# A change to a kernel

A Trainium2 kernel in raw Bass. Each change is traced through the code before it is run; then its result is given, and at the end why.

## The inputs

From the reference program:

~~~python
D_MODEL = 1024
BATCH = 1
SEQ = 512
DEPTH = 1
RET_HEADS = 4
RET_DK = 256
RET_DV = 512
RET_QK = RET_HEADS * RET_DK
RET_V = RET_HEADS * RET_DV
RET_CHUNK = 128
ROPE_BASE = 10000.0
LRU_WIDTH = 1536
LRU_BLOCKS = 8
LRU_BLOCK = LRU_WIDTH // LRU_BLOCKS
CONV_WIDTH = 4
LRU_C = 8.0
N_GROUPS = 4
EXPERTS_PER_GROUP = 8
N_EXPERTS = N_GROUPS * EXPERTS_PER_GROUP
TOP_K = 2
D_EXPERT = 512
MOE_ROWS = 128
IN_WIDTHS = (RET_QK, RET_QK, RET_V, RET_V, LRU_WIDTH, LRU_WIDTH, 2 * D_MODEL)
LN_EPS = 1e-5
DEEPNORM_ALPHA = (2.0 * DEPTH) ** 0.25
DEEPNORM_BETA = (8.0 * DEPTH) ** -0.25
kernel_name = 'hybrid_retention_rglru_hmoe_deepnorm'
~~~

The reference program's inputs, by name, type and shape:

~~~text
x: float32 [1, 512, 1024]
w_in: float32 [1, 1024, 11264]
b_merge: float32 [1, 2048]
conv_w: float32 [1, 4, 1536]
conv_b: float32 [1, 1536]
w_rg_r: float32 [1, 8, 192, 192]
b_rg_r: float32 [1, 1536]
w_rg_i: float32 [1, 8, 192, 192]
b_rg_i: float32 [1, 1536]
lru_lambda: float32 [1, 1536]
w_ret_o: float32 [1, 2048, 1024]
w_lru_o: float32 [1, 1536, 1024]
w_out: float32 [1, 1024, 1024]
ln1_g: float32 [1, 1024]
ln1_b: float32 [1, 1024]
w_group: float32 [1, 1024, 4]
b_group: float32 [1, 4]
w_exp_router: float32 [1, 1024, 32]
b_exp_router: float32 [1, 32]
w_e_gate: float32 [1, 32, 1024, 512]
w_e_up: float32 [1, 32, 1024, 512]
w_e_down: float32 [1, 32, 512, 1024]
ln2_g: float32 [1, 1024]
ln2_b: float32 [1, 1024]
~~~

## The kernel

This version passes the check below. Parts that the changes do not touch are left out, as marked.

~~~python
from contextlib import ExitStack
import numpy as np
import concourse.bass as bass
from concourse import mybir
F32 = mybir.dt.float32
F32R = mybir.dt.float32r
BF16 = mybir.dt.bfloat16
I32, U32 = mybir.dt.int32, mybir.dt.uint32
ALU = mybir.AluOpType
ACT = mybir.ActivationFunctionType
AX = mybir.AxisListType.X
ds = bass.ds
P = 128
TOKENS, D = 512, 1024
TT = TOKENS // P
KD = D // P
HEADS, DK, DV = 4, 256, 512
WIDTH, BLOCK = 1536, 192
WT = WIDTH // P
GROUPS, PER_GROUP, EXPERTS, FE = 4, 8, 32, 512
OFF_Q, OFF_K, OFF_V = 0, HEADS * DK, 2 * HEADS * DK
OFF_G = OFF_V + HEADS * DV
OFF_U = OFF_G + HEADS * DV
OFF_GATE = OFF_U + WIDTH
# ... lines 25 to 27 left out
ROWS = 64
# ... lines 29 to 33 left out
NEAR = 4
# ... lines 35 to 38 left out
V_CONV_W, V_CONV_B, V_BR, V_BI, V_LAM, V_MERGE, V_ROWS = 0, 48, 60, 72, 84, 96, 112
RING = 4
U_LRU = 0
U_GREC = U_LRU + 24
# ... lines 43 to 57 left out
class Unit:
    def __init__(self, base, j=0, i=0, per=0, ring=RING):
        assert per % ring == 0
        self.at = (base, i, per, ring)
        self.n = base + j + per * i
        self.j = j
        self.slot = (base + j) % ring
        self.fill = (base + j) // ring + (per // ring) * i + 1
    def ahead(self, d):
        base, i, per, ring = self.at
        return Unit(base, self.j + d, i, per, ring)
# ... lines 69 to 81 left out
def layer(nc, io, out):
    ctx = ExitStack()
    with ctx:
# ... lines 85 to 90 left out
        bank = ctx.enter_context(nc.psum_tensor("bank", [P, 8, 512], F32))
        xt_hi, xt_lo = at("xt_hi", 0, [P, KD, TOKENS], F32R), at("xt_lo", 16, [P, KD, TOKENS], F32R)
        raw = at("raw", 32, [P, RING, 1024])
        w_hi, w_lo = at("w_hi", 48, [P, RING, 1024], F32R), at("w_lo", 64, [P, RING, 1024], F32R)
        merge = at("merge", 80, [P, KD, TOKENS])
        x_rows = at("x_rows", 144, [P, TT, D])
        vec_rows = at("vec_rows", 160, [P, P])
# ... lines 98 to 146 left out
        def small(name, cols, dt=F32, size=4):
            t = at(name, c[0], [P, cols], dt)
            c[0] += (cols * size + 31) // 32 * 32 / 1024
            return t
        ident = small("ident", P)
        vec = small("vec", V_ROWS)
# ... lines 153 to 194 left out
        hi_done, split_done, units_done = sem("hi_done"), sem("split_done"), sem("units_done")
        vec_in, x_in, vec_turned, vec_ready = sem("vec_in"), [sem(f"x_in{t}") for t in range(TT)], sem("vec_turned"), sem("vec_ready")
        ident_ok, xt_turned, xt_hi_ok, xt_split = sem("ident_ok"), sem("xt_turned"), sem("xt_hi_ok"), sem("xt_split")
# ... lines 198 to 200 left out
        gelu_ok, gates_ok, tanh_ok, decay_ok, sqrt_ok, tail_ok, conv_read, lru_split = sem("gelu_ok"), sem("gates_ok"), sem("tanh_ok"), sem("decay_ok"), sem("sqrt_ok"), sem("tail_ok"), sem("conv_read"), sem("lru_split")
# ... lines 202 to 221 left out
        m_done = sem("m_done")
        xg_in, xe_turned, xe_ok = sem("xg_in"), sem("xe_turned"), sem("xe_ok")
        m_silu, h_ok, h_turned, ht_ok = sem("m_silu"), sem("h_ok"), sem("h_turned"), sem("ht_ok")
        pick_ok, yhi_ok, ylo_ok, z_made, z_added = sem("pick_ok"), sem("yhi_ok"), sem("ylo_ok"), sem("z_made"), sem("z_added")
        ovf_in, cur_w_ok, marks = sem("ovf_in"), sem("cur_w_ok"), sem("marks")
        pe_marks, x_idx_set = sem("pe_marks"), sem("x_idx_set")
        ln2_in = sem("ln2_in")
        f_mean, f_squares, f_std, f_ok, stored = (sem(n) for n in ("f_mean", "f_squares", "f_std", "f_ok", "stored"))
        eps_set, z_redone = sem("eps_set"), sem("z_redone")
        x2_hi_ok, x2_split = sem("x2_hi_ok"), sem("x2_split")
        w_in = io["w_in"][0].rearrange("(k p) n -> p k n", p=P)
        w_lru = io["w_lru_o"][0].rearrange("(k p) n -> p k n", p=P)
        w_ret = io["w_ret_o"][0].rearrange("(k p) n -> p k n", p=P)
        w_out = io["w_out"][0].rearrange("(k p) n -> k p n", p=P)
        w_gate = io["w_e_gate"][0].rearrange("e (a p b) n -> p e a (b n)", p=P, b=NEAR)
        w_up = io["w_e_up"][0].rearrange("e (a p b) n -> p e a (b n)", p=P, b=NEAR)
        w_down = io["w_e_down"][0].rearrange("e (h p b) n -> p e h (b n)", p=P, b=2)
        x_view = io["x"][0].rearrange("(t p) d -> t p d", p=P)
        out_view = out[0].rearrange("(t p) d -> t p d", p=P)
        def row(v):
            return v.rearrange("a n -> (a n)").partition_broadcast(P)
        block = ctx.enter_context(nc.Block())
        @block.sync
        def _(sp):
            def load(u, dst_cols, src, k):
                sp.wait_ge(split_done, u.n + 1)
                dst = raw[:, u.slot, 0:dst_cols].rearrange("p (k n) -> p k n", k=k)
# ... lines 249 to 257 stand in the diff
                for g, w in enumerate((io["w_rg_r"][0], io["w_rg_i"][0])):
                    a = w[ds(2 * s, 1)].rearrange("a i o -> (a i) o")
                    b = w[ds(2 * s + 1, 1)].rearrange("a i o -> (a i) o")
                    for rows, part, block in ((slice(0, P), 0, a[0:128]), (slice(0, 64), 2, a[128:192])):
                        for dst, src in [(0, slice(0, BLOCK))] if g == 0 else [(BLOCK, slice(P, BLOCK)), (BLOCK + 64, slice(0, P))]:
                            sp.dma_start(rg_raw[rows, part, dst:dst + src.stop - src.start], block[:, src]).then_inc(rg_in, 16)
                    for rows, part, block in ((slice(64, P), 2, b[0:64]), (slice(0, P), 1, b[64:192])):
                        for dst, src in [(BLOCK, slice(0, BLOCK))] if g == 0 else [(0, slice(64, BLOCK)), (P, slice(0, 64))]:
                            sp.dma_start(rg_raw[rows, part, dst:dst + src.stop - src.start], block[:, src]).then_inc(rg_in, 16)
            with sp.Fori(0, 2) as i:
                for half in range(2):
                    s = 2 * i + half
                    for j in range(3):
                        if half == 0 and j == 0:
                            with sp.If(i > 0):
                                load_cols(Unit(U_LRU, 0, i, 12), s * 384 + OFF_U)
                        else:
                            load_cols(Unit(U_LRU, 6 * half + j, i, 12), s * 384 + (OFF_U + P * j))
                    for j in range(3):
                        if j == 2:
                            load_gates(s)
                        load_cols(Unit(U_LRU, 6 * half + 3 + j, i, 12), s * 384 + (OFF_GATE + P * j))
            for k in range(KD):
                load_cols(Unit(U_GREC, k), OFF_MERGE + D + P * k)
            with sp.Fori(0, 4) as i:
                for cc in range(2):
                    for part_k in range(2):
                        load(Unit(U_LO, 2 * cc + part_k, i, 4), 768, w_lru[:, 6 * part_k:6 * part_k + 6, ds(i * 256 + cc * P, P)], 6)
            def load_qk(h, u):
                for j in range(4):
                    load_cols(u.ahead(j), h * DK + (OFF_Q + P * j if j < 2 else OFF_K + P * (j - 2)))
            def load_vg(h, u):
# ... lines 290 to 292 left out
                for j in range(4):
                    load_cols(u.ahead(4 + j), h * DV + (OFF_G + P * j))
# ... lines 295 to 304 left out
            for a in range(KD // NEAR):
                ks, rows_a = slice(NEAR * a, NEAR * a + NEAR), slice(P * NEAR * a, P * NEAR * (a + 1))
                sp.dma_start(w_rt_v[:, ks, 0:GROUPS], io["w_group"][0][rows_a].rearrange("(p b) n -> p b n", b=NEAR)).then_inc(router_in, 16)
                sp.dma_start(w_rt_v[:, ks, GROUPS:36], io["w_exp_router"][0][rows_a].rearrange("(p b) n -> p b n", b=NEAR)).then_inc(router_in, 16)
# ... lines 309 to 316 left out
            for k in range(KD):
                load_cols(Unit(U_GRET, k), OFF_MERGE + P * k)
            load_ret(HEADS - 1, Unit(U_RET3))
            for k in range(KD):
                u = Unit(U_OUT, k)
                sp.wait_ge(split_done, u.n + 1)
                sp.dma_start(raw[:, u.slot, :], w_out[k]).then_inc(loaded[u.slot], 16)
            def load_x2(t):
                sp.wait_ge(units_done, U_RET3 + t + 1 + RING)
# ... lines 326 to 374 left out
                with sp.Fori(0, MAX_OVERFLOW) as j:
                    with sp.If(n_over > j):
                        e = sp.value_load(ovf_row[0:1, ds(j + 16, 1)], min_val=0, max_val=EXPERTS - 1)
                        sp.wait_ge(m_done, 6 * j + M_END)
                        for half in range(2):
                            for x, w in enumerate((w_gate, w_up)):
                                sp.dma_start(m_raw[2 * half + x][:, :].rearrange("p (k n) -> p k n", k=1),
                                             expert(w, e, half, half + 1)).then_inc(ovf_in, 16)
                        for half in range(2):
                            sp.dma_start(m_raw[4 + half][:, :].rearrange("p (k n) -> p k n", k=1),
                                         expert(w_down, e, half, half + 1)).then_inc(ovf_in, 16)
            for t in range(TT):
                if t < TT - 1:
                    sp.wait_ge(f_ok, 2 * t + 2)
                    sp.dma_start(out_view[t], x2[:, t, :]).then_inc(stored, 16)
                else:
                    for half in range(2):
                        sp.wait_ge(f_ok, 2 * t + half + 1)
                        cols = slice(512 * half, 512 * half + 512)
                        sp.dma_start(out_view[t][:, cols], x2[:, t, cols]).then_inc(stored, 16)
            sp.wait_ge(stored, 16 * (TT + 1))
        @block.gpsimd
        def _(pool):
            steps = Steps(pool, pool_steps)
            pool.memset(ident[:, :], 0.0).then_inc(ident_ok, 1)
            pool.wait_ge(ident_ok, 1)
            pool.affine_select(out=ident[:, :], in_=ident[:, :], compare_op=ALU.not_equal, fill=1.0, base=0,
# ... lines 402 to 408 stand in the diff
            for k in range(KD):
                pool.wait_ge(gret_ok, k + 1)
                steps(pool.tensor_tensor(acc[:, k, :], acc[:, k, :], g_ret[:, k, :], ALU.mult))
                steps.wait()
                pool.tensor_tensor(acc[:, k, :], acc[:, k, :], merge[:, k, :], ALU.add).then_inc(acc_ok, 1)
            pool.wait_ge(proj_ok, 2 * TT)
            pool.iota(iota_g[:, :], pattern=[[1, 4]], base=-4, channel_multiplier=0, allow_small_or_imprecise_dtypes=True)
            pool.iota(iota_e[:, :], pattern=[[1, 8]], base=-8, channel_multiplier=0, allow_small_or_imprecise_dtypes=True)
            pool.iota(part[:, :], pattern=[[1, 1]], base=0, channel_multiplier=1, allow_small_or_imprecise_dtypes=True)
            pool.iota(over_c[:, :], pattern=[[1, OVER]], base=EXPERTS, channel_multiplier=0, allow_small_or_imprecise_dtypes=True)
            pool.iota(iota_r[:, :], pattern=[[1, ROWS]], base=0, channel_multiplier=0, allow_small_or_imprecise_dtypes=True)
            pool.iota(val_f[:, :], pattern=[[0, 2], [P, TT]], base=-NO_ROW, channel_multiplier=1, allow_small_or_imprecise_dtypes=True)
            pool.iota(val[:, :], pattern=[[0, 2], [P, TT]], base=0, channel_multiplier=1)
            pool.iota(iota_t[:, :], pattern=[[1, TOKENS]], base=0, channel_multiplier=0, allow_small_or_imprecise_dtypes=True)
            pool.memset(ones_bf[:, :], 1.0).then_inc(pads_ok, 1)
            pool.wait_ge(pads_ok, 1)
            pool.affine_select(out=tri_bf[:, :], in_=ones_bf[:, :], compare_op=ALU.is_gt, fill=0.0, base=0,
                               pattern=[[1, P]], channel_multiplier=-1).then_inc(consts_ok, 1)
            last_x = pool.to_reg(TOKENS - 1)
            def gather_rows(idx):
                pool.indirect_dma_start(xg[0:ROWS, :], None, x2_dram, bass.IndirectOffsetOnAxis(ap=idx, axis=0),
                                        bounds_check=last_x, oob_is_err=False).then_inc(xg_in, 16)
            pool.wait_ge(x2_stored, 16 * TT)
            pool.wait_ge(first_idx, 1)
            pool.wait_ge(xe_turned, 1)
            pool.memset(xg[0:ROWS, :], 0.0).then_inc(xg_clear, 1)
            pool.wait_ge(xg_clear, 1)
# ... lines 436 to 448 left out
                pool.wait_ge(z_made, 4 * LAST)
                with pool.Fori(0, MAX_OVERFLOW) as j:
                    with pool.If(n_over > j):
                        col = pool.value_load(ovf_row[0:1, ds(j, 1)], min_val=0, max_val=LIST_COLS - 1)
                        pool.wait_ge(xe_turned, j + EXPERTS)
                        pool.wait_ge(xg_in, 16 * j + 16 * (EXPERTS - 1))
                        pool.tensor_copy(x_idx[0:ROWS, :], lists[0:ROWS, ds(col, 1)]).then_inc(x_idx_set, 1)
                        pool.wait_ge(x_idx_set, j + 1)
                        pool.sem_inc(idx_ok, 1)
                        gather_rows(x_idx[0:ROWS, :])
        @block.scalar
        def _(act):
            def copy(dst, src):
                return act.activation(dst, src, ACT.Copy)
            def split_hi(u):
                act.wait_ge(loaded[u.slot], 16 * u.fill)
                act.wait_ge(units_done, u.n + 1)
                copy(w_hi[:, u.slot, :], raw[:, u.slot, :]).then_inc(hi_done, 1)
            def done(u):
                act.wait_ge(units_done, u.n + 1 + RING)
            act.sem_inc(tanh_ok, 3)
            act.sem_inc(sqrt_ok, 3)
            act.sem_inc(decay_ok, 3)
            vectors = [("conv_w", V_CONV_W, 48), ("conv_b", V_CONV_B, 12), ("b_rg_r", V_BR, 12),
                       ("b_rg_i", V_BI, 12), ("lru_lambda", V_LAM, 12), ("b_merge", V_MERGE, 16)]
            for name, r, n in vectors:
                src = io[name][0]
# ... lines 476 to 484 stand in the diff
            act.activation(cur[:, 12:24], cur[:, 0:12], ACT.Exp, scale=-1.0).then_inc(lam_e, 1)
            def tail_gates(s, b):
                def gate(dst, g, j, x, where, first):
                    act.wait_ge(rg_done, 6 * s + where + 6)
                    bias = cur_v[dst:dst + x.shape[0], b, 5 + g, j:j + 1]
                    ins = act.activation((r_t, i_t)[g][dst:dst + x.shape[0], j, :], x, ACT.Sigmoid, bias=bias)
                    if not first:
                        ins.then_inc(gates_ok, 1)
                act.wait_ge(tail_ok, 3 * s + 4)
                for g, x in ((0, bank[:, 0, :]), (1, bank[:, 6, :])):
                    gate(0, g, 0, x, 2 * g + 2, False)
                act.wait_ge(tail_ok, 3 * s + 5)
                gate(0, 0, 1, bank[0:64, 1, :], 6, True)
                gate(64, 0, 1, bank[64:128, 7, :], 6, False)
                gate(0, 1, 1, bank[64:128, 1, :], 6, True)
                gate(64, 1, 1, bank[0:64, 7, :], 6, False)
                act.wait_ge(tail_ok, 3 * s + 6)
                for g, x in ((0, bank[:, 2, :]), (1, bank[:, 3, :])):
                    gate(0, g, 2, x, 2 * g + 2, False)
            def tail_decay(s, b):
                act.wait_ge(lru_split, 3 * s + 3)
                for j in range(3):
                    act.wait_ge(gates_ok, 6 * s + 2 * j + 1 + 6)
                    act.activation(s_t[:, j, :], r_t[:, j, :], ACT.Tanh, scale=cur_rate[:, 6 * b + j:6 * b + j + 1]).then_inc(tanh_ok, 1)
                for j in range(3):
                    act.wait_ge(tanh_ok, 3 * s + j + 1 + 3)
                    act.activation(r_t[:, j, :], r_t[:, j, :], ACT.Exp, scale=cur_rate[:, 6 * b + 3 + j:6 * b + 4 + j]).then_inc(decay_ok, 1)
                for j in range(3):
                    act.activation(s_t[:, j, :], s_t[:, j, :], ACT.Sqrt).then_inc(sqrt_ok, 1)
            def evict_u(s, b, j, u):
# ... lines 515 to 517 left out
                copy(u_ext[:, j, 3:3 + TOKENS], bank[:, j, :])
                act.activation(conv[:, j, :], bank[:, j, :], ACT.Identity, bias=cur_v[:, b, 4, j:j + 1],
                               scale=cur_v[:, b, 3, j:j + 1]).then_inc(u_out, 1)
            with act.Fori(0, 2) as i:
                for half in range(2):
                    s = 2 * i + half
                    u = [Unit(U_LRU, 6 * half + j, i, 12) for j in range(6)]
# ... lines 525 to 540 left out
                    copy(rg_hi[:, :, :], rg_raw[:, :, :]).then_inc(rg_hi_ok, 1)
                    for j in range(3):
                        act.wait_ge(conv_ok, 3 * s + j + 1)
                        copy(conv_hi[:, j, :], conv[:, j, :]).then_inc(conv_hi_ok, 1)
# ... lines 545 to 552 left out
            def grec(k):
                done(Unit(U_GREC, k))
                act.activation(merge[:, k, :], bank[:, (4, 5, 2, 3)[k % 4], :], ACT.Sigmoid,
                               bias=vec[:, V_MERGE + KD + k:V_MERGE + KD + k + 1]).then_inc(grec_ok, 1)
# ... lines 557 to 568 left out
            def hi_qk(h, a, b):
                for x in range(a, b):
                    act.wait_ge(roped, 4 * h + x + 1)
                    act.wait_ge(scored, 4 * h + 4)
                    copy(qk_hi[:, x, :], rope_o[:, x, :]).then_inc(qk_hi_ok, 1)
            def hi_ret(h):
                for j in range(4):
                    act.wait_ge(retf_ok, 4 * h + j + 1)
                    act.wait_ge(pv_ok, 4 * h + 8)
                    copy(ret_hi[:, j, :], gated[:, j, :]).then_inc(ret_hi_ok, 1)
# ... lines 579 to 586 left out
            def act_vg(h, u):
# ... lines 588 to 591 left out
                for t in range(TT):
                    copy(v_hi[:, t, :], bank[:, 4 + t, :]).then_inc(v_hi_ok, 1)
                at_p = 0
                for k in range(TT):
                    w = TOKENS - k * P
                    act.wait_ge(masked_ok, 4 * h + k + 1)
                    copy(p_hi[:, at_p:at_p + w], p_f[:, at_p:at_p + w]).then_inc(p_hi_ok, 1)
# ... lines 599 to 617 left out
            for k in range(KD):
# ... lines 619 to 622 left out
                act.activation(g_ret[:, k, :], bank[:, k % 4, :], ACT.Sigmoid, bias=vec[:, V_MERGE + k:V_MERGE + k + 1]).then_inc(gret_ok, 1)
                if k == 3:
                    hi_ret(HEADS - 1)
            def split_out_hi(n):
# ... lines 627 to 629 left out
                act.wait_ge(loaded[u.slot], 16 * u.fill)
                act.wait_ge(units_done, U_RET3 + RING)
                copy(wo_hi[:, :, n - U_OUT, :], raw[:, u.slot, :].rearrange("p (b n) -> p b n", b=2)).then_inc(hi_done, 1)
            nxt = U_RET3 + 3
            for j in range(4):
# ... lines 635 to 637 left out
                for k in (2 * j, 2 * j + 1):
# ... lines 639 to 642 left out
                    for side in range(2):
                        last = copy(mrg[side][:, :, 0, k, :], acc[:, k, 256 * side:256 * side + 256].rearrange("p (t n) -> p t n", t=2))
                    last.then_inc(mrg_hi_ok, 1)
            assert nxt == U_END
            def x2t_out(t):
# ... lines 648 to 655 left out
                if t < TT - 1:
                    copy(x2_t[:, t % 2, :].rearrange("p (b n) -> p b n", b=2), bank[:, 4:6, :]).then_inc(x2t_ok, 1)
                else:
                    copy(x2_t[:, t % 2, 0:512], bank[:, 4, :]).then_inc(x2t_ok, 1)
                    act.wait_ge(x2_turned, 2 * TT)
                    copy(x2_t[:, t % 2, 512:1024], bank[:, 5, :]).then_inc(x2t_rest, 1)
                    act.wait_ge(x2_ok, TT + 1)
                    act.dma_start(x2_dram[t * P:(t + 1) * P, :], x2[:, t, :]).then_inc(x2_stored, 16)
            def order_rows(dst, given):
                for a in range(KD // NEAR):
                    cols = slice(P * NEAR * a, P * NEAR * (a + 1))
                    last = copy(stored_rows(dst[:, cols]), by_rows(given[:, cols]))
# ... lines 668 to 678 left out
            def xe_out(s):
                act.wait_ge(xe_turned, s + 1)
                copy(xe[:, :, :], bank_x[:, :, :]).then_inc(xe_ok, 1)
# ... lines 682 to 688 left out
            def ht_out(s, dst):
                act.wait_ge(h_turned, s + 1)
                copy(dst[:, :, :], bank_t[:, :, :]).then_inc(ht_ok, 1)
# ... lines 692 to 695 left out
            for half in range(2):
                copy(rows_0[:, 256 * half:256 * half + 256], bank[:, 4, 256 * half:256 * half + 256]).then_inc(rows_ok, 1)
            act.wait_ge(xe_turned, 1)
            for half, ok in enumerate((xe_ok, xe_rest)):
                copy(xe[:, 4 * half:4 * half + 4, :], bank[:, 5, :].rearrange("p (k h n) -> p h k n", h=2, n=ROWS)[:, half, :, :]).then_inc(ok, 1)
# ... lines 701 to 713 left out
            def rows_high(t):
                finished(gu_unit(LAST - 1))
                act.wait_ge(z_added, 4 * (LAST - 2) + t + 1)
                copy(x2_hi[:, t, :], x2[:, t, :]).then_inc(x2_hi_ok, 1)
# ... lines 718 to 738 left out
            for t in range(TT):
                mean, squares, std = (stats[:, 12 * t + x:12 * t + x + 1] for x in range(1, 4))
                scratch = unused[:, :].rearrange("q (c n) -> q c n", c=2)
                act.wait_ge(z_made, 4 * (LAST - 1) + t + 1)
                act.wait_ge(f_std, t + 1)
                act.activation(scratch, z_end[t], ACT.Identity, scale=-1.0 / D, accum_out=mean).then_inc(f_mean, 1)
                act.wait_ge(f_mean, t + 1)
                act.activation(scratch, scratch, ACT.Square, bias=mean, scale=-float(D), accum_out=squares).then_inc(f_squares, 1)
                act.wait_ge(f_squares, t + 1)
                act.activation(std, squares, ACT.Sqrt, bias=mv[:, 0:1], scale=1.0 / D).then_inc(f_std, 1)
        @block.vector
        def _(dve):
            step = Steps(dve, dve_steps)
            def tt(dst, a, b, op):
                return dve.tensor_tensor(dst, a, b, op)
            def sub(dst, a, b_r):
                return dve.tensor_tensor(dst, a, b_r.bitcast(F32), ALU.subtract)
            def split_lo(u):
                dve.wait_ge(hi_done, u.n + 1)
                sub(w_lo[:, u.slot, :], raw[:, u.slot, :], w_hi[:, u.slot, :]).then_inc(split_done, 1)
            def done(u):
                dve.wait_ge(units_done, u.n + 1 + RING)
            dve.sem_inc(split_done, RING)
            dve.sem_inc(rg_split, 1)
            dve.sem_inc(tail_ok, 6)
            dve.sem_inc(conv_read, 3)
            dve.sem_inc(lru_split, 3)
# ... lines 766 to 777 stand in the diff
                split_lo(Unit(U_LRU, j))
            dve.wait_ge(vec_ready, 1)
            lam, mag, e, s, s2, q = vec[:, V_LAM:V_LAM + 12], cur[:, 0:12], cur[:, 12:24], cur[:, 24:36], inv[:, 0:12], inv[:, 12:24]
            neg = inv[:, 24:36]
            step(dve.tensor_scalar(neg, lam, -1.0, None, ALU.mult))
            step.wait()
            tt(mag, lam, neg, ALU.max).then_inc(lam_e, 1)
            dve.wait_ge(lam_e, 2)
            step(dve.tensor_scalar(q, e, 2.0, None, ALU.add))
            step.wait()
            step(dve.reciprocal(s, q))
            step.wait()
            step(tt(s, s, e, ALU.mult))
            step.wait()
            step(tt(s2, s, s, ALU.mult))
            step.wait()
            step(dve.tensor_scalar(q, s2, 1.0 / 19, None, ALU.mult))
            for k in range(8, 0, -1):
                step.wait()
                step(dve.scalar_tensor_tensor(q, q, 1.0 / (2 * k + 1), s2, ALU.add, ALU.mult))
            step.wait()
            step(dve.scalar_tensor_tensor(q, q, 1.0, s, ALU.add, ALU.mult))
            step(dve.tensor_scalar(neg, neg, 0.0, 4.0, ALU.max, ALU.mult))
            step.wait()
            dve.scalar_tensor_tensor(rate[:, :], q, 8.0, neg, ALU.mult, ALU.add).then_inc(rate_ok, 1)
            dve.wait_ge(rate_ok, 1)
            def gated_input(s, j):
                dve.wait_ge(gates_ok, 6 * s + 2 * j + 2 + 6)
# ... lines 806 to 819 left out
            def lru_parts(s):
# ... lines 821 to 823 left out
                for j in range(3):
                    k = 3 * s + j
                    at_k = slice(k, k + 1) if isinstance(k, int) else ds(k, 1)
# ... lines 827 to 829 left out
                    sub(lo, s_t[:, j, :], h).then_inc(lru_split, 1)
# ... lines 831 to 838 left out
            vec_k = vec[:, 0:84].rearrange("p (k t) -> p k t", t=WT)
# ... lines 840 to 844 left out
            def lru_slots(i, half):
                s = 2 * i + half
                u = [Unit(U_LRU, 6 * half + j, i, 12) for j in range(6)]
# ... lines 848 to 873 left out
                sub(rg_lo[:, :, :], rg_raw[:, :, :], rg_hi[:, :, :]).then_inc(rg_split, 1)
                for j in range(3):
                    dve.wait_ge(conv_hi_ok, 3 * s + j + 1)
                    sub(conv_lo[:, j, :], conv[:, j, :], conv_hi[:, j, :]).then_inc(conv_split, 1)
# ... lines 878 to 912 left out
            def lo_qk(h, a):
                for x in (a, a + 1):
                    dve.wait_ge(qk_hi_ok, 4 * h + x + 1)
                    sub(qk_lo[:, x, :], rope_o[:, x, :], qk_hi[:, x, :]).then_inc(qk_split, 1)
# ... lines 917 to 920 left out
            def lo_ret(h):
                for j in range(4):
                    dve.wait_ge(ret_hi_ok, 4 * h + j + 1)
                    sub(ret_lo[:, j, :], gated[:, j, :], ret_hi[:, j, :]).then_inc(ret_split, 1)
# ... lines 925 to 941 left out
            def dve_vg(h, u):
                for j in range(4):
                    split_lo(u.ahead(j + 3))
                for t in range(TT):
                    dve.wait_ge(v_hi_ok, 4 * h + t + 1)
                    sub(v_lo[:, t, :], bank[:, 4 + t, :], v_hi[:, t, :]).then_inc(v_split, 1)
# ... lines 948 to 955 left out
                for k, (a, b) in enumerate(spans):
                    dve.wait_ge(p_hi_ok, 4 * h + k + 1)
                    sub(p_lo[:, a:b], p_f[:, a:b], p_hi[:, a:b]).then_inc(p_split, 1)
# ... lines 959 to 998 left out
            def split_out_lo(n):
                u = Unit(n)
                dve.wait_ge(hi_done, n + 1)
                if n < U_OUT:
                    sub(w_lo[:, u.slot, :], raw[:, u.slot, :], w_hi[:, u.slot, :]).then_inc(split_done, 1)
                else:
                    for half in range(2):
                        last = sub(wo_lo[half][:, n - U_OUT, :], raw[:, u.slot, 512 * half:512 * half + 512], wo_hi[:, half, n - U_OUT, :])
# ... lines 1007 to 1009 left out
            for j in range(4):
# ... lines 1011 to 1021 left out
                for k in pair:
                    dve.wait_ge(mrg_hi_ok, k + 1)
                    for side in range(2):
                        last = sub(mrg[side][:, :, 1, k, :], acc[:, k, 256 * side:256 * side + 256].rearrange("p (t n) -> p t n", t=2), mrg[side][:, :, 0, k, :])
# ... lines 1026 to 1030 left out
            def layer_norm(t, ln, mid, start, end, var, std, ok):
# ... lines 1032 to 1044 left out
                for c_ in range(2):
                    cols = slice(512 * c_, 512 * c_ + 512)
# ... lines 1047 to 1049 left out
                    last = dve.scalar_tensor_tensor(end(x2[:, t, cols]), start(mid[:, c_, :]), scale_v[:, 1:2], end(ln[:, 1, cols]), ALU.mult, ALU.add)
# ... lines 1051 to 1073 left out
            early, late = slice(0, TT - 1), slice(TT - 1, TT)
# ... lines 1075 to 1093 left out
            def mask(r):
                n = many(r) * GROUPS
                cols = slice(EXPERTS * r.start, EXPERTS * r.stop)
                step(dve.scalar_tensor_tensor(masked[:, cols].rearrange("p (g e) -> p g e", e=PER_GROUP),
                                              hot_g[:, GROUPS * r.start:GROUPS * r.stop].unsqueeze(2).to_broadcast([P, n, PER_GROUP]),
                                              -3.0e38, logit[:, cols].rearrange("p (g e) -> p g e", e=PER_GROUP), ALU.mult, ALU.add))
# ... lines 1100 to 1247 left out
            def add_z(a, first=False, tiles=range(TT)):
                for t in tiles:
# ... lines 1250 to 1255 left out
            def rows_low(t):
                dve.wait_ge(x2_hi_ok, t + 1)
                dve.wait_ge(z_added, 4 * (LAST - 2) + t + 1)
                sub(x2_lo[:, t, :], x2[:, t, :], x2_hi[:, t, :]).then_inc(x2_split, 1)
            for e in range(LAST):
                if e:
                    add_z(4 * (e - 1), e == 1, (0, 1))
                if e == LAST - 1:
                    dve.wait_ge(m_done, gu_unit(LAST - 1) + 2)
                    step(dve.tensor_copy(ident_r[:, :], ident[:, :]))
# ... lines 1266 to 1291 left out
                        dve.wait_ge(cur_w_ok, 2 * j + 2)
                        build_pick(pick, cur_t[:, 0:1])
                        gate_up_rows(j + EXPERTS)
                        y_low(j + EXPERTS, 1, y_lo, y_hi, cur_w[:, 0:1])
                        add_z(4 * j + 4 * LAST)
                dve.wait_ge(z_redone, TT)
            dve.wait_ge(ln2_in, 32)
            for t in range(TT):
                mean, std, std_inv = stats[:, 12 * t + 1:12 * t + 2], stats[:, 12 * t + 3:12 * t + 4], stats[:, 12 * t + 4:12 * t + 5]
                halves = [slice(512 * c_, 512 * c_ + 512) for c_ in range(2)]
                dve.wait_ge(f_mean, t + 1)
                for c_, cols in enumerate(halves):
                    step(dve.scalar_tensor_tensor(x2[:, t, cols].rearrange("q (p b) -> q p b", b=NEAR), z_end[t][:, c_, :].rearrange("q (b p) -> q p b", b=NEAR),
                                                  mean, ln2[:, 0, cols].rearrange("q (p b) -> q p b", b=NEAR), ALU.add, ALU.mult))
                dve.wait_ge(f_std, t + 2)
                step(dve.reciprocal(std_inv, std))
                step.wait()
                for cols in halves:
                    dve.scalar_tensor_tensor(x2[:, t, cols], x2[:, t, cols], std_inv, ln2[:, 1, cols], ALU.mult, ALU.add).then_inc(f_ok, 1)
        @block.tensor
        def _(pe):
            def products(dst, pairs, first=True, last=True):
                n = len(pairs)
                for x, (sh, sl, mh, ml) in enumerate(pairs):
                    pe.matmul(dst, sh, mh, start=first and x == 0, stop=False)
                    pe.matmul(dst, sh, ml, start=False, stop=False)
                    ins = pe.matmul(dst, sl, mh, start=False, stop=last and x == n - 1)
# ... lines 1319 to 1329 stand in the diff
            pe.sem_inc(units_done, RING)
            pe.sem_inc(rg_done, 6)
            pe.sem_inc(scored, 4)
            pe.sem_inc(pv_ok, 4)
            pe.sem_inc(turned, 4)
            pe.sem_inc(gates_ok, 6)
            pe.sem_inc(gelu_ok, 3)
            pe.sem_inc(normed_ok, 4)
            pe.wait_ge(ident_ok, 2)
# ... lines 1339 to 1359 stand in the diff
                    return part[:, at:at + P]
                def both_gates(part):
                    return part[:, P:2 * P]
                def whole(b, w_of, t):
                    hi, lo = w_of(rg_hi), w_of(rg_lo)
                    pe.matmul(bank[:, b, :], hi, conv_hi[:, t, :], start=True, stop=False)
                    pe.matmul(bank[:, b, :], hi, conv_lo[:, t, :], start=False, stop=False)
                    pe.matmul(bank[:, b, :], lo, conv_hi[:, t, :], start=False, stop=False)
                def half_rows(banks, w_of):
                    for x, (w, c_) in enumerate(((rg_hi, conv_hi), (rg_hi, conv_lo), (rg_lo, conv_hi))):
                        for block, b in enumerate(banks):
                            side = slice(64 * block, 64 * block + 64)
                            last = pe.matmul(bank[:, b, :], w_of(w, side, block), c_[side, 1, :], start=False, stop=x == 2)
                    last.then_inc(rg_done, 2)
                pe.wait_ge(rg_split, s + 2)
                pe.wait_ge(u_out, 3 * s + 1)
                pe.wait_ge(conv_split, 3 * s + 1)
                for g, b in ((0, 0), (1, 6)):
                    whole(b, lambda w, g=g: corner(w[:, 0, :], g, 0), 0)
                pe.wait_ge(u_out, 3 * s + 2)
                whole(1, lambda w: both_gates(w[:, 0, :]), 0)
                pe.wait_ge(u_out, 3 * s + 3)
                pe.wait_ge(gelu_ok, 3 * s + 1 + 3)
                pe.wait_ge(conv_split, 3 * s + 3)
                for g, b in ((0, 2), (1, 3)):
                    whole(b, lambda w, g=g: corner(w[:, 1, :], g, 1), 2)
                whole(7, lambda w: both_gates(w[:, 1, :]), 2)
                for g, banks in ((0, (0, 2)), (1, (6, 3))):
                    half_rows(banks, lambda w, side, block, g=g: corner(w[side, 2, :], g, block))
                half_rows((1, 7), lambda w, side, block: both_gates(w[side, 2, :]))
            for i in range(2):
# ... lines 1391 to 1398 stand in the diff
                            pe.wait_ge(gates_ok, 6 * s + 6)
                        cols_unit(Unit(U_LRU, 6 * half + 3 + j, i, 12), 3 + j)
                    rg_tiles(s)
            for k in range(KD):
                if k < 2:
                    pe.wait_ge(gelu_ok, 12 + 3)
                elif k < 4:
                    pe.wait_ge(gates_ok, 24 + 6)
                else:
                    pe.wait_ge(grec_ok, k - 3)
                cols_unit(Unit(U_GREC, k), (4, 5, 2, 3)[k % 4])
            pe.wait_ge(lru_split, WT + 3)
            pe.wait_ge(gates_ok, 24 + 6)
            with pe.Fori(0, 4) as i:
                for cc in range(2):
                    pe.wait_ge(lo_ok, 2 * i + cc + 1)
                    for j in range(2):
                        u = Unit(U_LO, 2 * cc + j, i, 4)
                        ready(u)
                        products(bank[:, cc, :], [(w_hi[:, u.slot, P * k:P * k + P], w_lo[:, u.slot, P * k:P * k + P],
                                                   lru_hi[:, 6 * j + k, :], lru_lo[:, 6 * j + k, :]) for k in range(6)],
                                 j == 0, j == 1).then_inc(units_done, 1)
            pe.wait_ge(lo_ok, 7 + 2)
            pe.wait_ge(grec_ok, KD)
            def pe_qk(h, u, ret=None):
                for j in range(4):
                    if j == 3 and ret is not None:
# ... lines 1426 to 1429 left out
                    cols_unit(u.ahead(j), j)
            def turn(h):
                pe.wait_ge(normed_ok, 4 * h + 8)
                for j in range(4):
                    pe.wait_ge(silu_ok, 4 * h + j + 1)
                    for t in range(TT):
                        last = pe.transpose(bank[:, 4 + j, P * t:P * t + P], normed[:, t, P * j:P * j + P], ident[:, :])
                    last.then_inc(turned, 1)
            def pe_vg(h, u):
                for m in range(4):
                    ready(u.ahead(m))
                    slot = u.ahead(m).slot
                    for t in range(TT):
                        if m == 0:
                            pe.wait_ge(ret_out, 8 * h + 4 + t + 1)
                        last = products(bank[:, 4 + t, :], [
                            (xt_hi[:, 2 * m + k, P * t:P * t + P], xt_lo[:, 2 * m + k, P * t:P * t + P],
                             w_hi[:, slot, DV * k:DV * k + DV], w_lo[:, slot, DV * k:DV * k + DV]) for k in range(2)], m == 0, m == 3)
                    last.then_inc(units_done, 1)
                pe.wait_ge(qk_split, 4 * h + 4)
                for c_ in range(TT):
                    q0 = P * c_
                    products(bank[:, c_, 0:TOKENS - q0], [(qk_hi[:, 2 + k, q0:q0 + P], qk_lo[:, 2 + k, q0:q0 + P],
                                                          qk_hi[:, k, q0:TOKENS], qk_lo[:, k, q0:TOKENS]) for k in range(2)]).then_inc(scored, 1)
                for j in range(4):
                    pe.wait_ge(v_split, 4 * h + j + 1)
                    cols_unit(u.ahead(4 + j), 4 + j)
                spans = [0, 512, 896, 1152]
                for t in range(TT):
                    pe.wait_ge(p_split, 4 * h + t + 1)
                    products(bank[:, t, :], [(p_hi[:, spans[k] + P * (t - k):spans[k] + P * (t - k) + P],
                                              p_lo[:, spans[k] + P * (t - k):spans[k] + P * (t - k) + P],
                                              v_hi[:, k, :], v_lo[:, k, :]) for k in range(t + 1)]).then_inc(pv_ok, 1)
            def pe_ret(h, u):
                pe.wait_ge(ret_split, 4 * h + 8)
                for j in range(4):
                    ready(u.ahead(j))
                    slot = u.ahead(j).slot
                    for k in (2 * j, 2 * j + 1):
                        if k >= 4:
                            pe.wait_ge(ret_out, 8 * h + k - 3 + 8)
                        last = products(bank[:, 4 + k % 4, :], [
                            (w_hi[:, slot, 256 * x + P * (k % 2):256 * x + P * (k % 2) + P],
                             w_lo[:, slot, 256 * x + P * (k % 2):256 * x + P * (k % 2) + P],
                             ret_hi[:, x, :], ret_lo[:, x, :]) for x in range(4)])
                    last.then_inc(units_done, 1)
# ... lines 1476 to 1481 left out
            for k in range(KD):
# ... lines 1483 to 1487 left out
                cols_unit(Unit(U_GRET, k), k % 4)
            pe_ret(HEADS - 1, Unit(U_RET3))
            def turn_x2(t):
# ... lines 1491 to 1493 left out
                for k in range(KD):
# ... lines 1495 to 1497 left out
                    last = pe.transpose(bank[:, 4 + k // 4, P * (k % 4):P * (k % 4) + P], x2[:, t, P * k:P * k + P], ident[:, :])
                    if k % 4 == 3:
                        last.then_inc(x2_turned, 1)
            def router(t):
                pe.wait_ge(x2t_ok, t + 1)
                pe.wait_ge(router_in, 96)
                for k in range(KD):
                    if t == TT - 1 and k == 4:
                        pe.wait_ge(x2t_rest, 1)
                    for side in (0, ROWS):
                        last = pe.matmul(bank[side:side + ROWS, 6 if t < TT - 1 else 1, 36 * t:36 * t + 36], x2_t[:, t % 2, P * k + side:P * k + side + ROWS],
                                         w_rt[:, 36 * k:36 * k + 36], start=k == 0, stop=k == KD - 1)
                last.then_inc(routed, 1)
            def project(half, t, ks):
                for k in ks:
# ... lines 1513 to 1515 left out
                    last = products(bank[:, t, :], [
                        (mrg[t // 2][:, t % 2, 0, k, :], mrg[t // 2][:, t % 2, 1, k, :],
                         wo_hi[:, half, k, :], wo_lo[half][:, k, :])], k == 0, k == KD - 1)
                if ks[-1] == KD - 1:
# ... lines 1520 to 1535 left out
            def keep_warm(n):
                for _ in range(n):
                    pe.matmul(bank[:, 0, 0:P], ident[:, :], ident[:, :], start=True, stop=True)
# ... lines 1539 to 1542 left out
            def rank(tiles):
                for t in tiles:
# ... lines 1545 to 1566 left out
            def lists_part(js):
                for j in js:
                    for side in (0, ROWS):
                        last = pe.matmul(bank[side:side + ROWS, 3, 0:2 * EXPERTS], hot_r[:, j, :], ids[:, j, :], start=j == 0, stop=j == 2 * TT - 1)
# ... lines 1571 to 1576 left out
            for k in range(NEAR):
                pe.wait_ge(rows_ok, 1 + k // 2)
                last = pe.transpose(bank[:, 5, P * k:P * k + P], rows_0[:, P * k:P * k + P], ident[:, :])
            last.then_inc(xe_turned, 1)
            lists_part(range(3, 2 * TT)).then_inc(first_built, 1)
            def turn_x(s):
# ... lines 1583 to 1585 left out
                for k in range(KD):
                    last = pe.transpose(bank_x[:, k, :], xg[0:ROWS, P * k:P * k + P], ident[0:ROWS, 0:ROWS])
# ... lines 1588 to 1590 left out
            def gate_up_half(half, gate, up):
                for k in range(4):
                    for side, w in ((0, gate), (ROWS, up)):
                        last = pe.matmul(bank[side:side + ROWS, 0, :], xe[:, 4 * half + k, :], w[:, FE * k:FE * k + FE],
# ... lines 1595 to 1608 left out
            def turn_h(s):
# ... lines 1610 to 1613 left out
                for k in range(FE // P):
                    last = pe.transpose(bank_t[:, k, :], h_rows[0:ROWS, P * k:P * k + P], ident[0:ROWS, 0:ROWS])
# ... lines 1616 to 1631 left out
            def combine(a, tiles, sources, first=False):
                for t in tiles:
                    if not (first and t < 2):
                        pe.wait_ge(z_added, a + (t - 1))
                    for x, (choose, high, low) in enumerate(sources):
                        for y in (high, low):
                            for b in range(2):
                                side = ROWS * b
                                last = pe.matmul(bank[:, (2 if t % 2 == 0 else 6) + b, :], choose[side:side + ROWS, P * t:P * t + P],
                                                 y[side:side + ROWS, :], start=x == 0 and y is high,
                                                 stop=x == len(sources) - 1 and y is low)
                    last.then_inc(z_made, 1)
            def combine_next(e, tiles):
                pe.wait_ge(ylo_ok, e + 1)
                pe.wait_ge(pick_ok, e + 1)
                combine(4 * e, tiles, [(pick, y_hi, y_lo)], e == 0)
# ... lines 1648 to 1651 left out
            pe.transpose(bank[0:1, 7, 256:256 + P], ovf_col[:, :], ident[:, :]).then_inc(ovf_turned, 1)
# ... lines 1653 to 1678 left out
            def finish_rows(t, last_expert, choose, high, low):
                for y in (high, low):
                    for b in range(2):
                        side = ROWS * b
                        last = pe.matmul(z_end[t][:, b, :], choose[side:side + ROWS, P * t:P * t + P], y[side:side + ROWS, :],
# ... lines 1684 to 1700 left out
            with pe.If(n_over > 0):
# ... lines 1702 to 1720 left out
                for t in range(TT):
                    for b in range(2):
                        last = pe.matmul(z_end[t][:, b, :], ident[:, :], x2[:, t, 512 * b:512 * b + 512], start=True, stop=True)
# ... lines 1724 to 1728 left out
    half = DK // 2
# ... lines 1730 to 1743 left out
    given.update(rope=rope, decay=decay)
# ... lines 1745 to 1752 left out
~~~

## The check

Each version is built for the chip and then run in the instruction-level simulator with its race detector on. The run must end, and the outputs must be finite and agree with the reference within bounds. A version can fail by a data race, a semaphore race, a deadlock, NaN or inf, wrong values, a read of memory that it has not written, or a refusal by the build. The simulator fills memory that was never written with NaN and refuses most reads of bytes that still belong to an earlier tile.

## Change 1, to the kernel above

~~~diff
--- before.py
+++ after.py
@@ -249,9 +249,8 @@
                 sp.dma_start(dst, src).then_inc(loaded[u.slot], 16)
             def load_cols(u, col):
                 load(u, 1024, w_in[:, :, ds(col, P)] if not isinstance(col, int) else w_in[:, :, col:col + P], KD)
+            load_cols(Unit(U_LRU), OFF_U)
             for t in range(TT):
-                if t == TT - 1:
-                    load_cols(Unit(U_LRU), OFF_U)
                 sp.dma_start(x_rows[:, t, :], x_view[t]).then_inc(x_in[t], 16)
             def load_gates(s):
                 sp.wait_ge(rg_split, s + 1)
@@ -402,7 +401,7 @@
                                pattern=[[-1, P]], channel_multiplier=1).then_inc(ident_ok, 1)
             pool.memset(lists[:, :], NO_ROW).then_inc(list_set, 1)
             pool.wait_ge(list_set, 1)
-            pool.wait_ge(xt_split, KD)
+            pool.wait_ge(xt_split, 2 * KD)
             pool.dma_start(list_dram.rearrange("(p n) a -> p (n a)", p=P), lists[:, 0:ROWS * LIST_COLS // P]).then_inc(list_empty, 16)
             pool.dma_start(list_w_dram.rearrange("(p n) a -> p (n a)", p=P), lists[:, 0:ROWS * LIST_COLS // P]).then_inc(list_empty, 16)
             pool.wait_ge(ret_out, 8 * HEADS)
@@ -476,9 +475,11 @@
                 src = src.rearrange("k (t p) -> (k t) p", p=P) if name == "conv_w" else src.rearrange("(t p) -> t p", p=P)
                 act.dma_start(vec_rows[r:r + n, :], src).then_inc(vec_in, 16)
             split_hi(Unit(U_LRU))
-            for k in range(KD):
-                act.wait_ge(xt_turned, k + 1)
-                copy(xt_hi[:, k, :], bank[:, k, :]).then_inc(xt_hi_ok, 1)
+            for side in range(2):
+                cols = slice(256 * side, 256 * side + 256)
+                for k in range(KD):
+                    act.wait_ge(xt_turned, KD * side + k + 1)
+                    copy(xt_hi[:, k, cols], bank[:, k, cols]).then_inc(xt_hi_ok, 1)
             for j in (1, 2):
                 split_hi(Unit(U_LRU, j))
             act.wait_ge(lam_e, 1)
@@ -766,12 +767,15 @@
             dve.sem_inc(lo_ok, 2)
             dve.sem_inc(ret_split, 4)
             dve.sem_inc(ret_out, 8)
-            dve.wait_ge(vec_turned, 1)
-            dve.tensor_copy(vec[:, :], bank[:, 7, 384:384 + V_ROWS]).then_inc(vec_ready, 1)
             split_lo(Unit(U_LRU))
-            for k in range(KD):
-                dve.wait_ge(xt_hi_ok, k + 1)
-                sub(xt_lo[:, k, :], bank[:, k, :], xt_hi[:, k, :]).then_inc(xt_split, 1)
+            for side in range(2):
+                cols = slice(256 * side, 256 * side + 256)
+                if side:
+                    dve.wait_ge(vec_turned, 1)
+                    dve.tensor_copy(vec[:, :], bank[:, 7, 384:384 + V_ROWS]).then_inc(vec_ready, 1)
+                for k in range(KD):
+                    dve.wait_ge(xt_hi_ok, KD * side + k + 1)
+                    sub(xt_lo[:, k, cols], bank[:, k, cols], xt_hi[:, k, cols]).then_inc(xt_split, 1)
             step(dve.memset(u_ext[:, :, 0:3], 0.0))
             step.wait()
             for j in (1, 2):
@@ -1319,11 +1323,9 @@
                 return ins
             def ready(u):
                 pe.wait_ge(split_done, u.n + 1 + RING)
-            def cols_unit(u, b, splitting=False):
+            def cols_unit(u, b):
                 ready(u)
                 for k in range(KD):
-                    if splitting:
-                        pe.wait_ge(xt_split, k + 1)
                     last = products(bank[:, b, :], [(w_hi[:, u.slot, P * k:P * k + P], w_lo[:, u.slot, P * k:P * k + P],
                                                      xt_hi[:, k, :], xt_lo[:, k, :])], k == 0, k == KD - 1)
                 last.then_inc(units_done, 1)
@@ -1339,21 +1341,33 @@
             def warm(n):
                 for _ in range(n):
                     pe.matmul(bank[:, 6, P * (TT - 1):P * TT], ident[:, :], ident[:, :], start=True, stop=True)
-            warm(7)
-            for t in range(TT):
-                if t == TT - 1:
-                    pe.wait_ge(vec_in, 96)
-                    pe.transpose(bank[:, 7, P * t:P * t + V_ROWS], vec_rows[0:V_ROWS, :], ident[0:V_ROWS, 0:V_ROWS]).then_inc(vec_turned, 1)
-                if t:
-                    warm((1, 1, 4)[t - 1])
-                pe.wait_ge(x_in[t], 16)
+            def turn_x_rows(tiles, counted):
                 for k in range(KD):
-                    if t == TT - 1 and k == KD - 1:
-                        pe.wait_ge(vec_ready, 1)
-                    last = pe.transpose(bank[:, k, P * t:P * t + P], x_rows[:, t, P * k:P * k + P], ident[:, :])
-                    if t == TT - 1:
+                    for t in tiles:
+                        if k == 0:
+                            pe.wait_ge(x_in[t], 16)
+                        if t == TT - 1 and k == KD - 1:
+                            pe.wait_ge(vec_ready, 1)
+                        last = pe.transpose(bank[:, k, P * t:P * t + P], x_rows[:, t, P * k:P * k + P], ident[:, :])
+                    if counted:
                         last.then_inc(xt_turned, 1)
-            pe.wait_ge(xt_split, 1)
+            def first_unit(side, ks):
+                u, cols = Unit(U_LRU), slice(256 * side, 256 * side + 256)
+                for k in ks:
+                    pe.wait_ge(xt_split, KD * side + k + 1)
+                    last = products(bank[:, 0, cols], [(w_hi[:, u.slot, P * k:P * k + P], w_lo[:, u.slot, P * k:P * k + P],
+                                                        xt_hi[:, k, cols], xt_lo[:, k, cols])], k == 0, k == KD - 1)
+                return last
+            warm(12)
+            turn_x_rows((0,), False)
+            warm(1)
+            turn_x_rows((1,), True)
+            ready(Unit(U_LRU))
+            first_unit(0, range(KD))
+            pe.wait_ge(vec_in, 96)
+            pe.transpose(bank[:, 7, P * (TT - 1):P * (TT - 1) + V_ROWS], vec_rows[0:V_ROWS, :], ident[0:V_ROWS, 0:V_ROWS]).then_inc(vec_turned, 1)
+            turn_x_rows((2, 3), True)
+            first_unit(1, range(KD)).then_inc(units_done, 1)
             def rg_tiles(s):
                 def corner(part, g, block):
                     at = 256 * g if block == 0 else 256 * (1 - g)
@@ -1391,8 +1405,9 @@
                 for half in range(2):
                     s = 2 * i + half
                     for j in range(3):
-                        pe.wait_ge(gates_ok, 6 * s + (1, 4, 5)[j])
-                        cols_unit(Unit(U_LRU, 6 * half + j, i, 12), j, half == 0 and j == 0)
+                        if s or j:
+                            pe.wait_ge(gates_ok, 6 * s + (1, 4, 5)[j])
+                            cols_unit(Unit(U_LRU, 6 * half + j, i, 12), j)
                     for j in range(3):
                         pe.wait_ge(gelu_ok, 3 * s + j + 1)
                         if j == 0:
~~~

### Trace

1. The hunks, in order.
- sp: `load_cols(Unit(U_LRU), OFF_U)` moves ahead of the four `x_rows` loads. It touches `raw` slot 0, `loaded[0]`, `split_done` and `x_in`.
- pool: the wait on `xt_split` goes from 8 to 16.
- act: the `xt_hi` copy is split into two column halves, 0:256 and 256:512, of banks 0 to 7. It waits on `xt_turned` 1..16 and increments `xt_hi_ok` 16 times.
- dve: the `vec` copy from bank 7 moves between the halves. The `xt_lo` subtraction is split the same way, and `xt_split` counts to 16.
- pe `cols_unit`: `splitting` and its `xt_split` waits are removed.
- pe prologue: new `turn_x_rows` and `first_unit`, which writes bank 0 by halves. The vec transpose into bank 7 moves, `warm(12)` and `warm(1)` write bank 6, and the final `pe.wait_ge(xt_split, 1)` is removed.
- pe LRU loop: unit 0 is skipped when s = 0 and j = 0.

2. sp order. `load` waits for `split_done >= 1`, which `dve.sem_inc(split_done, RING)` meets at once. Unit 0 has slot 0 and fill 1, and act's `split_hi` waits for `loaded[0] >= 16` as before. Each `x_in[t]` has its own semaphore. Closed.

3. Counts. `turn_x_rows((0,), False)` adds nothing to `xt_turned`. `turn_x_rows((1,), True)` adds 8, one per k, and `turn_x_rows((2, 3), True)` adds 8 more, for 16 in total. Act's last wait is 8·1+7+1 = 16. `xt_hi_ok` and `xt_split` also reach 16, which matches pool's `2 * KD`. `units_done`: `first_unit(1, ...)` adds the one increment that the skipped `cols_unit` gave, so unit numbering is kept. `ready(Unit(U_LRU))` waits for `split_done >= 5`, which dve's `split_lo` gives before its side-0 loop. Every count agrees.

4. Side 0, banks 0 to 7, columns 0:256. Tile 0 writes columns 0:128 and tile 1 writes 128:256 of bank k. The Trainium skill, "TensorE: Matmul & The Clock Gate", states that matmuls start and complete in program order. So the increment on the tile-1 transpose of bank k also covers the tile-0 one. Act reads bank k after `xt_turned >= k+1`, while PE has moved to bank k+1. Dve reads bank k after `xt_hi_ok >= k+1`. `warm(1)` writes bank 6 columns 384:512 before tile 1 and therefore before `xt_turned` 7. No overlap on side 0.

5. `first_unit(0, ...)` writes `bank[:, 0, 0:256]`. Does it overwrite the transposed x before it is read? At k = 0 it waits for `xt_split >= 1`, which is dve's subtraction from bank 0 columns 0:256, itself after act's copy. Later k wait for 2..8, so after k = 7 PE knows that all side-0 reads of all banks are done. The group has `start=True` at k = 0 and `stop` at k = 7, with no other write to bank 0 between them. The operands are 128×128 stationary and 128×256 moving in F32R, with an output of 256 fp32 inside one bank. Closed by `pe.wait_ge(xt_split, KD * side + k + 1)`.

6. The vec transpose writes bank 7 columns 384:496 after `vec_in >= 96` (six DMAs × 16) and after `xt_split >= 8`. Bank 7's side-0 readers are done by then. Dve waits for `vec_turned >= 1` and copies to `vec`. PE's transpose at t = 3, k = 7 waits for `vec_ready >= 1`, so columns 384:512 are safe.

7. The same loop at k = 7 has an earlier instruction. `for t in tiles` runs t = 2 first and issues `pe.transpose(bank[:, 7, 256:384], ...)`. The guard `if t == TT - 1 and k == KD - 1` is false for t = 2, so no wait on `vec_ready` comes before it. The waits PE passes between the vec transpose and this write are `x_in[2]` and `x_in[3]`, both DMA semaphores. Dve's read `bank[:, 7, 384:384 + V_ROWS]` waits only for `vec_turned`. Nothing PE waits on before the t = 2 write depends on that read, since `xt_split >= 8` comes before the read in dve's order. So a PE write to bank 7 columns 256:384 and a DVE read of bank 7 columns 384:496, both on 128 partitions, are unordered.

8. Do disjoint columns save it? The Trainium skill, "PSUM — Partial Sum Buffer", states that two engines on one bank and quadrant collide even at different addresses, and that guarding must be by bank and quadrant. In the passing code the t = 2 transposes came before the vec transpose in PE order, and the only later write to bank 7 waited for `vec_ready`. The new order puts one unguarded write after it. The timing is close too: only 14 transposes lie between the vec transpose and this write, while dve wakes and copies 112 columns. The pair is unordered on every schedule, which is a PSUM bank conflict.

9. Other banks on side 1. PE's writes to bank k columns 256:512 follow all side-0 reads (step 5). Act reads bank k after `xt_turned >= 9+k`, which is incremented on the t = 3 transpose. Dve follows through `xt_hi_ok`. `first_unit(1, ...)` at k = 0 waits for `xt_split >= 9`, dve's side-1 read of bank 0, before writing columns 256:512. The transposes into bank 0 and the side-1 `start=True` clear the written bits but not the data, and columns 0:256 get no further accumulation, so the side-0 result stays. No fault in these banks.

10. Deadlock test. Dve's `vec_turned` wait needs `first_unit(0)`, which needs `xt_split` 1..8 from dve's side 0, earlier in dve's order. PE's `vec_ready` wait needs only `vec_turned`. Act's side-1 wait for 16 needs `vec_ready`, which dve gives before its own side-1 loop. The chain runs forward with no cycle.

11. Removed waits. `cols_unit` lost its `xt_split` waits, but `first_unit(1)` ends with `xt_split >= 16`. Units 1 and 2 therefore write banks 1 and 2 after the last reads and read complete `xt_hi` and `xt_lo`. The skipped `gates_ok >= 1` at s = 0 was met by the preset 6. The definition of `s` depends on Python's `for i in range(2)`, so `if s or j` is static. Act's wait before `evict_u` reads bank 0 is in lines left out, and the `units_done` count behind it is unchanged.

12. Weighing. Counts, values and operand shapes hold, and no wait cycle appears. The one fault found is the unordered pair in bank 7: PE's t = 2, k = 7 transpose against dve's `vec` copy. It is unordered on every schedule and is met in the prologue. The doubt is whether the detector judges by bank or by byte, since the columns are disjoint. The check names PSUM bank conflicts among data races, so the forecast is a failure by data race.

Verdict before the run: it fails with a data race (chance of passing: 22 in 100).

### Result

The version failed with a data race.

~~~text
PsumBankConflict: PSUM bank conflict (core 0): DVE READ(bank) and the earlier PE WRITE(bank) both use PSUM bank 7, partitions 0-31, and nothing orders them: the earlier instruction is PE instruction #69 and engine DVE is only synchronized with PE instructions through #54.
Prior Instruction I-4823 :  PE Matmult out=[dt.float32@bank_set+3840:[[4096, 128], [1, 128]]] in=[dt.float32@ident_138_set:[[128, 128], [1, 128]], dt.float32@x_rows_55_set+2944:[[4096, 128], [1, 128]]] start_tensor_calc=True stop_tensor_calc=True is_transpose=True tile_size=(128, 128) tile_position=(0, 0) 
Current Instruction I-2741 : DVE TensorCopy wait:S[vec_turned]>=1 out=[dt.float32@vec_139_set:[[112, 128], [1, 112]]] in=[dt.float32@bank_set+3968:[[4096, 128], [1, 112]]]  update:S[vec_ready]++1
~~~

## Trying a fix

Step 7 found it. Offsets 3840 and 3968 are bank 7, columns 256 and 384: PE #69 is the t = 2, k = 7 transpose, and DVE's `vec` copy knows PE only through #54. `vec_ready` must precede that transpose.

~~~diff
--- before.py
+++ after.py
@@ -1347,5 +1347,5 @@
                         if k == 0:
                             pe.wait_ge(x_in[t], 16)
-                        if t == TT - 1 and k == KD - 1:
+                        if t == TT - 2 and k == KD - 1:
                             pe.wait_ge(vec_ready, 1)
                         last = pe.transpose(bank[:, k, P * t:P * t + P], x_rows[:, t, P * k:P * k + P], ident[:, :])
~~~

PE now waits for the `vec` copy before its first side-1 write to bank 7, and queue order carries the wait to t = 3. Tiles 0 and 1 never meet the guard, so the wait cannot come before `vec_turned`; DVE's copy needs only side 0 and `vec_turned`, so no cycle arises. No count changes. The remaining risk is a fault in left-out lines, such as a bank 0 reader, that the first message hid. Chance of passing: 90 in 100.

The patched version passed the check.

The pass confirms that waiting for `vec_ready` before the t = 2 transpose suffices in the simulator; the patched version was not run on a chip. The patch cures the fault and adds no more order than the bank rule asks for. It gives up only the overlap of the t = 2, k = 7 transpose with the `vec` copy; the column-half split stays whole.

## Why change 1 failed

The rule that decides the case is in the Trainium skill, "PSUM — Partial Sum Buffer": two engines must be ordered per bank and quadrant, even on disjoint columns. Before the change the same guard was enough, because the t = 2 transposes preceded the vec transpose in PE's stream. By that page a run on a chip would go wrong whenever the two accesses overlap in time, with a collision error and likely wrong `vec` values (not run).

The trace in hindsight. Step 12 has a false sentence: it says the check names PSUM bank conflicts among data races, but the check as printed does not mention them; only the result shows that such a conflict counts as a data race. Step 7 decided it, and step 8 supplied the bank rule; its count of 14 transposes in between matches #54 and #69. "The timing is close too" in step 8 was a guess that no run shows, and the finding did not need it. Step 11 rested on left-out lines for act's wait before `evict_u`; the patched version's pass shows no fault there in the simulator. The doubt in step 12, bank or byte, is settled: the detector reported disjoint columns of bank 7.

To carry over. When a loop nest of PE writes is reordered or its tiles regrouped, re-evaluate each index-guarded wait and find the first write into a bank and quadrant that another engine may still be reading. The wait belongs before that write, even if its columns are disjoint from the read.
